# A change to a kernel

A Trainium2 kernel in Tile. Each change is traced through the code before it is run; then its result is given, and at the end why.

## The inputs

From the reference program:

~~~python
D_MODEL = 2048
BATCH = 1
SEQ = 512
DEPTH = 1
CHUNK = 64
Q_BLOCK = 128
D_MIX = D_MODEL
HGRN_WIDTH = D_MIX // 2
HGRN_DK = 128
HGRN_HEADS = HGRN_WIDTH // HGRN_DK
HGRN_DV = HGRN_WIDTH // HGRN_HEADS
FOX_WIDTH = D_MIX - HGRN_WIDTH
FOX_HEAD_DIM = 128
FOX_HEADS = FOX_WIDTH // FOX_HEAD_DIM
D_FF = ((8 * D_MODEL // 3 + 255) // 256) * 256
CONV_WIDTH = 3
EPS = 1e-6
FOX_GATE_BIAS_OFFSET = 2.0
IN_SIZES = (HGRN_HEADS * HGRN_DK, HGRN_HEADS * HGRN_DK, HGRN_WIDTH, HGRN_WIDTH,
            FOX_WIDTH, FOX_WIDTH, FOX_WIDTH, FOX_HEADS)
D_IN = sum(IN_SIZES)
kernel_name = "hymba_hgrn2_fox_convffn_block"
_drawn_inputs = setup_inputs
def setup_inputs(seed: int = 0) -> dict:
    key = jax.random.key(seed)
    ks = jax.random.split(key, 16)
    nrm = lambda k, shape, s: jax.random.normal(k, shape, jnp.float32) * s
    return {
        'x': nrm(ks[0], (BATCH, SEQ, D_MODEL), 1.0),
        'norm1_gain': 1.0 + nrm(ks[1], (DEPTH, D_MODEL), 0.02),
        'w_in': nrm(ks[2], (DEPTH, D_MODEL, D_IN), D_MODEL ** -0.5),
        'hgrn_lb_param': nrm(ks[3], (DEPTH + 1, HGRN_HEADS * HGRN_DK), 0.5),
        'hgrn_norm_gain': 1.0 + nrm(ks[4], (DEPTH, HGRN_DV), 0.02),
        'fox_gate_bias': FOX_GATE_BIAS_OFFSET + nrm(ks[5], (DEPTH, FOX_HEADS), 0.1),
        'w_out': nrm(ks[6], (DEPTH, D_MIX, D_MODEL), D_MIX ** -0.5),
        'norm2_gain': 1.0 + nrm(ks[7], (DEPTH, D_MODEL), 0.02),
        'w_ffn_gate': nrm(ks[8], (DEPTH, D_MODEL, D_FF), D_MODEL ** -0.5),
        'w_ffn_up': nrm(ks[9], (DEPTH, D_MODEL, D_FF), D_MODEL ** -0.5),
        'ffn_conv_w': nrm(ks[10], (DEPTH, CONV_WIDTH, D_FF), CONV_WIDTH ** -0.5),
        'ffn_conv_b': nrm(ks[11], (DEPTH, D_FF), 0.02),
        'w_ffn_down': nrm(ks[12], (DEPTH, D_FF, D_MODEL), D_FF ** -0.5),
        'final_norm_gain': 1.0 + nrm(ks[13], (D_MODEL,), 0.02),
    }
def setup_inputs(seed=0):
    import zlib
    import numpy as np
    out = dict(_drawn_inputs(seed))
    spreads = {}
    factors = {'norm1_gain': 2.73,
     'hgrn_norm_gain': 6.597,
     'fox_gate_bias': 3.868,
     'norm2_gain': 4.107,
     'ffn_conv_b': 6.111,
     'final_norm_gain': 2.776}
    for name, (base, spread) in spreads.items():
        noise = np.random.default_rng([zlib.crc32(name.encode()), seed]).standard_normal(out[name].shape)
        drawn = base * np.exp(spread * noise) if base else spread * noise
        out[name] = __import__('jax').numpy.asarray(drawn.astype(out[name].dtype))
    for name, factor in factors.items():
        out[name] = (out[name] * factor).astype(out[name].dtype)
    return out
~~~

## The kernel

This version passes the check below. Parts that the changes do not touch are left out, as marked.

~~~python
from contextlib import ExitStack
import concourse.bass as bass
import concourse.tile as tile
from concourse import mybir
from concourse._compat import with_exitstack
from concourse.masks import make_identity
F32 = mybir.dt.float32
F32R = mybir.dt.float32r
I32 = mybir.dt.int32
AF = mybir.ActivationFunctionType
ALU = mybir.AluOpType
AX = mybir.AxisListType
P = 128
T = 512
D = 2048
KT = D // P
NH = 8
FF = 5632
NF = FF // P
GF = 11
NG = NF // GF
EPS = 1e-6
SCALE = 128.0**-0.5
NEG = -1.0e30
RAW = 1024
PIECE = 512
NLATE = 4
ND = KT - NLATE
WOPEN = 4
FBW = 40
AHEAD = 2
WARM = 10
NPIECE_A = 72 * KT * P // PIECE
NPIECE_D = NF * KT * P // PIECE
QH = T // 2
KP = KT // 2
FORM = KP * P
LEAD = 2
DMA_SUMS = False
C_G1, C_G2, C_G3 = 0, 16, 32
C_LB = 48
C_HG = 64
C_CW = 65
C_CB = C_CW + 3 * NF
C_FB = C_CB + NF
N_C = C_FB + 1
@with_exitstack
def tile_hymba_block(ctx: ExitStack, tc: tile.TileContext, xT, wst, wgu, wdn, wfb, consts, out, out_t):
    nc = tc.nc
    v, s, pe, gp = nc.vector, nc.scalar, nc.tensor, nc.gpsimd
    pools = {}
    def opened(name, bufs, side="left", **kw):
        cm = tc.tile_pool(name=name, bufs=bufs, side=side, reuse_waits="tile", **kw)
        pools[name] = (cm, cm.__enter__())
        return pools[name][1]
    def closed(*names):
        for name in names:
            pools.pop(name)[0].__exit__(None, None, None)
    cp = opened("cp", 1)
    sm = opened("sm", 2)
    mm = opened("mm", 4, space=bass.MemoryType.PSUM)
    mx = opened("mx", 4, space=bass.MemoryType.PSUM)
    pa = opened("pa", 32)
    wr = opened("wr", 2)
    wp = opened("wp", 4)
    cm = opened("cm", 1, "right")
    po = opened("po", 34, "right")
    px = opened("px", 16, "right")
    def A(dt=F32):
        return pa.tile([P, T], dt, name="at", tag="a")
    def O(dt=F32, shape=(P, T)):
        return po.tile(list(shape), dt, name="ot", tag="o")
    def X():
        return px.tile([P, T], F32, name="xt", tag="x")
    def MM():
        return mm.tile([P, T], F32, name="mmt", tag="mm")
    def MX():
        return mx.tile([P, T], F32, name="mxt", tag="mx")
    def f32(ap):
        return ap.bitcast(F32)
    con = cp.tile([P, N_C], F32, name="con")
    s.dma_start(out=con, in_=consts)
    ones = cp.tile([P, P], F32, name="ones")
    gp.memset(ones, 1.0)
    lead = sm.tile([P, 1], F32, name="lead")
    s.activation(lead, ones[:, 0:1], AF.Copy)
    warm = MX()
    for _ in range(WARM):
        pe.matmul(warm[:, 0:P], lhsT=ones, rhs=ones, start=True, stop=True)
    ident = cp.tile([P, P], F32, name="ident")
    make_identity(nc, ident)
    onesd = cm.tile([P, P], F32R, name="onesd")
    gp.memset(f32(onesd), 1.0 / P)
    epst = cp.tile([P, 1], F32, name="epst")
    gp.memset(epst, EPS)
    causal = cm.tile([P, P], F32, name="causal")
    gp.memset(causal, 1.0)
    gp.affine_select(out=causal, in_=causal, compare_op=ALU.is_ge, fill=0.0, base=0,
                     pattern=[[1, P]], channel_multiplier=-1)
    cmask = cm.tile([P, P], F32, name="cmask")
    gp.memset(cmask, 0.0)
    gp.affine_select(out=cmask, in_=cmask, compare_op=ALU.is_ge, fill=NEG, base=0,
                     pattern=[[-1, P]], channel_multiplier=1)
    class Stream:
        def __init__(self, src, npiece, wr, wp):
            self.src, self.npiece, self.wr, self.wp = src, npiece, wr, wp
            self.n = 0
            self.made = 0
            self.parts = {}
            self.pool = None
        def make(self):
# ... lines 112 to 114 left out
            if roff == 0:
                self.raw = self.wr.tile([P, RAW], F32, name="raw", tag="raw")
# ... lines 117 to 119 left out
            if self.pool is None:
                hi = self.wp.tile([P, PIECE], F32R, name="whi", tag="whi")
                lo = self.wp.tile([P, PIECE], F32R, name="wlo", tag="wlo")
# ... lines 123 to 128 left out
        def piece(self, ahead):
            piece, off = divmod(self.n * P, PIECE)
            while self.made <= min(piece + ahead, self.npiece - 1):
                self.make()
            self.parts = {p: x for p, x in self.parts.items() if p >= piece}
            return *self.parts[piece], off
        def block(self, ahead=AHEAD):
            hi, lo, off = self.piece(ahead)
            self.n += 1
            return hi[:, off:off + P], lo[:, off:off + P]
        def four(self, ahead=AHEAD):
            hi, lo, _ = self.piece(ahead)
            self.n += 4
            return hi, lo
    ws = Stream(wst, NPIECE_A, wr, wp)
    side = []
    def run(e):
        while e[1] <= 0:
            n = next(e[0], None)
            if n is None:
                side.remove(e)
                break
            e[1] = n
    def start(gen):
        side.append([gen, 0])
        run(side[-1])
    def step():
        for e in list(side):
            e[1] -= 1
            run(e)
    def finish():
        while side:
            step()
    def mms(ps, blocks, hs, first=True, last=True, ts=slice(0, T)):
        n = len(blocks)
        for i, (k, a, b) in enumerate(blocks):
            xh, xl = hs[k]
            pe.matmul(ps, lhsT=a, rhs=xh[:, ts], start=(first and i == 0), stop=False)
            pe.matmul(ps, lhsT=a, rhs=xl[:, ts], start=False, stop=False)
            pe.matmul(ps, lhsT=b, rhs=xh[:, ts], start=False, stop=(last and i == n - 1))
    def unit(ps, ks, hs, first=True, last=True):
        for i, k in enumerate(ks):
            mms(ps, [(k, *ws.block())], hs, first and i == 0, last and i == len(ks) - 1)
            step()
    def split(src, new, scale=None):
        hi, lo = new(F32R), new(F32R)
        if scale is None:
            s.activation(hi, src, AF.Copy)
            v.tensor_tensor(lo, src, f32(hi), op=ALU.subtract)
        else:
            s.activation(hi, src, AF.Copy, scale=scale)
            v.scalar_tensor_tensor(lo, src, scale, f32(hi), op0=ALU.mult, op1=ALU.subtract)
        return hi, lo
    def square_acc(acc, src, first, eng=v):
        if first:
            s.activation(acc, src, AF.Square)
        else:
            sq = sm.tile([P, T], F32, name="sq", tag="sq")
            sq = sq[:, 0:src.shape[1]]
            s.activation(sq, src, AF.Square)
            eng.tensor_tensor(acc, acc, sq, op=ALU.add)
    def rms_stats(accs, put, gap=0):
        n = accs[0].shape[1]
        m = n // P
        if gap:
            yield gap
        st = MX()
        for i in range(m):
            for j, acc in enumerate(accs):
                pe.matmul(st[:, i:i + 1], lhsT=acc[:, i * P:(i + 1) * P], rhs=ones[:, 0:1],
                          start=(j == 0), stop=(j == len(accs) - 1))
        va = sm.tile([P, 4], F32, name="va")[:, 0:m]
        v.tensor_scalar(va, st[:, 0:m], 1.0 / D, EPS, op0=ALU.mult, op1=ALU.add)
        sd = sm.tile([P, 4], F32, name="sd")[:, 0:m]
        s.activation(sd, va, AF.Sqrt)
        r0 = sm.tile([P, 4], F32, name="r0")[:, 0:m]
        v.reciprocal(r0, sd)
        u = sm.tile([P, 4], F32, name="u")[:, 0:m]
        for i in range(m):
            r = r0[:, i:i + 1]
            v.tensor_scalar(u[:, i:i + 1], r, r, va[:, i:i + 1], op0=ALU.mult, op1=ALU.mult)
        v.tensor_scalar(u, u, -0.5, 1.5, op0=ALU.mult, op1=ALU.add)
        dg = sm.tile([P, T], F32, name="dg", tag="sq")[:, 0:n]
        for i in range(m):
            v.tensor_scalar(dg[:, i * P:(i + 1) * P], ident, u[:, i:i + 1], r0[:, i:i + 1],
                            op0=ALU.mult, op1=ALU.mult)
        if gap:
            yield gap
        bc = MX()
        pe.matmul(bc[:, 0:n], lhsT=ones, rhs=dg, start=True, stop=True)
        put(u, r0, bc[:, 0:n])
    hs = []
    acc1 = O()
    def load_x(k):
        xk = X()
        nc.sync.dma_start(out=xk, in_=xT[k * P:(k + 1) * P, :])
        hs.append(split(xk, A, con[:, C_G1 + k:C_G1 + k + 1]))
        return xk
    def v_unit(first=False):
        pss = [MM() for _ in range(4)]
        for k in range(KT):
# ... lines 230 to 242 left out
    def v_out(pss):
        vt = []
        for i in range(4):
            t = X()
            if i % 2 == 0:
                s.activation(t, pss[i], AF.Copy, scale=rt1[:, i:i + 1])
            else:
                v.tensor_scalar_mul(t, pss[i], rt1[:, i:i + 1])
            vt.append(t)
        return vt
    def v_out_split(pss):
        vt = []
        for i in range(3):
            hi = px.tile([P, T], F32R, name="xt", tag="x")
            s.activation(hi, pss[i], AF.Copy, scale=rt1[:, i:i + 1])
            lo = px.tile([P, T], F32R, name="xt", tag="x")
            v.scalar_tensor_tensor(lo, pss[i], rt1[:, i:i + 1], f32(hi), op0=ALU.mult, op1=ALU.subtract)
            vt.append((hi, lo))
        t = X()
        v.tensor_scalar_mul(t, pss[3], rt1[:, 3:4])
        vt.append(t)
        return vt
    rt1 = cp.tile([P, 4], F32, name="rt1")
    R = cp.tile([P, T], F32, name="R", tag="R")
    def put1(u, r0, bc):
        v.tensor_tensor(rt1, u, r0, op=ALU.mult)
        s.activation(R, bc, AF.Copy)
    def before(k):
        for j in range(max(2 * k - 1, 0), min(2 * k + 1, KT)):
            xs.append(load_x(j))
        if k == 12:
            start(rms_stats([acc1], put1, 7))
    def after(k):
        for j in range(max(2 * k - 8, 0), min(2 * k - 6, KT)):
            square_acc(acc1, xs[j], j == 0, gp)
# ... lines 278 to 280 left out
    lmx = cp.tile([P, NH], F32, name="lmx")
    v.tensor_tensor(lmx, lbp[:, 0, :], lbp[:, 1, :], op=ALU.max)
    le = cp.tile([P, 2, NH], F32, name="le")
# ... lines 284 to 288 left out
    lb = cp.tile([P, NH], F32, name="lb")
    v.tensor_tensor(lb, le[:, 0, :], lmx, op=ALU.mult)
    lc = cp.tile([P, NH], F32, name="lc")
    v.tensor_tensor(lc, le[:, 1, :], lmx, op=ALU.mult)
    nlc = cp.tile([P, NH], F32, name="nlc")
# ... lines 294 to 297 left out
    for nm in ("qm", "qi", "km", "ke"):
        scl[nm] = [cm.tile([P, 4, 2], F32, name=f"s{nm}{b}") for b in range(2)]
# ... lines 300 to 302 left out
    def until(st, name):
        while name not in st:
            yield 1
    def project(st, name):
        ps = MM()
        unit(ps, range(KT), hs)
        st[name] = ps
    def hgrn_mix(h, vt, st):
# ... lines 311 to 336 left out
        v.tensor_tensor(z, z, ei, op=ALU.mult)
        def scaled(src, sc):
            t = O()
            v.tensor_tensor(t.rearrange("p (c b t) -> p c b t", b=2, t=64),
                            src.rearrange("p (c b t) -> p c b t", b=2, t=64),
                            sc.unsqueeze(3).broadcast_to([P, 4, 2, 64]), op=ALU.mult)
            return t
# ... lines 344 to 351 left out
        at = O()
# ... lines 353 to 375 left out
        S = O()
# ... lines 377 to 389 left out
        parts = split(osq, O)
        yield 6
        pms = MX()
        for i, part in enumerate(parts):
# ... lines 394 to 403 left out
    def hgrn_gate(st):
        yield from until(st, "g")
        g = O()
        v.tensor_tensor(g, st["g"], R, op=ALU.mult)
        sg = O()
        s.activation(sg, g, AF.Sigmoid)
        v.tensor_tensor(g, g, sg, op=ALU.mult)
        st["gate"] = g
    def hgrn(h, vt):
        st = {}
        start(hgrn_gate(st))
        start(hgrn_mix(h, vt, st))
        for name in "zqg":
            project(st, name)
    sel = cm.tile([FBW, NH], F32R, name="sel")
    cq = cm.tile([P, 4, NH], F32, name="cq")
    wfs, c2 = [], []
    def gate_weights():
        gp.memset(f32(sel), 0.0)
        s.activation(sel[0:NH], ident[0:NH, 0:NH], AF.Copy)
        s.activation(sel[32:FBW], ident[32:FBW, 32:FBW], AF.Copy)
        for i in range(2):
            raw = sm.tile([P, 8, NH], F32, name="wf")
            gp.dma_start(out=raw, in_=wfb[:, 8 * i:8 * i + 8])
            wf = O(F32R, (P, 8, FBW))
            gp.memset(f32(wf), 0.0)
            s.activation(wf[:, :, 0:NH], raw, AF.Copy)
            v.tensor_tensor(wf[:, :, 32:FBW], raw, f32(wf[:, :, 0:NH]), op=ALU.subtract)
            wfs.append(wf)
    def O8():
        return O(F32, (NH, T))
# ... lines 435 to 456 left out
        s2 = O8()
        v.tensor_tensor(s2, ex, ex, op=ALU.mult)
# ... lines 459 to 483 left out
    def gates():
        pf = MM()
        for k in range(KT):
            for i in range(2):
                pe.matmul(pf[0:FBW], lhsT=wfs[k // 8][:, k % 8], rhs=hs[k][i],
                          start=(k == 0 and i == 0), stop=(k == KT - 1 and i == 1))
        start(gates_mix(pf))
# ... lines 491 to 498 left out
    def fox_mix(h, vt, st):
# ... lines 500 to 515 left out
        last = sm.tile([P, P], F32, name="last")
        def scores(i):
# ... lines 518 to 527 left out
            nm = sm.tile([P, 1], F32, name="nm")
            v.reduce_max(nm, t[:, 0:n], axis=AX.X, negate=True)
            rs = sm.tile([P, 1], F32, name="rs")
# ... lines 531 to 534 left out
        def turn(i, t):
            n = (i + 1) * P
            pp = MX()
            for j in range(i + 1):
                pe.transpose(pp[:, j * P:(j + 1) * P], t[:, j * P:(j + 1) * P], ident)
            for j in range(i + 1):
                src = pp[:, j * P:(j + 1) * P]
                if j == 3:
                    s.activation(last, src, AF.Copy)
                else:
                    cs = slice(i * P, n)
                    s.activation(pts[j][0][:, cs], src, AF.Copy)
                    v.tensor_tensor(pts[j][1][:, cs], src, f32(pts[j][0][:, cs]), op=ALU.subtract)
        yield 6
        ts = []
        for i in range(4):
            ts.append(scores(i))
            yield 3
            if i >= 1:
# ... lines 554 to 556 left out
        yield 5
        pout = MX()
        for j in range(3):
            hi, lo = vt[j]
            mms(pout[:, j * P:T], [(0, hi[:, vs], lo[:, vs])], [pts[j]], first=(j == 0), last=False,
                ts=slice(j * P, T))
        pe.matmul(pout[:, 3 * P:T], lhsT=vt[3][:, vs], rhs=last, start=False, stop=True)
        o = O()
        s.activation(o, pout, AF.Copy)
        oo[NH + h] = o
    def fox(h, vt):
        st = {}
        start(fox_mix(h, vt, st))
        for name in "kq":
            project(st, name)
    for half in range(2):
        vts = v_out_split(v_unit())
        for h in range(4 * half, 4 * half + 4):
            fox(h, vts)
    dr = opened("dr", 1, space=bass.MemoryType.DRAM)
    x1d = dr.tile([KT, P, T], F32, name="x1d")
    actd = dr.tile([NF, 2, P, T], F32, name="actd")
    os_ = {}
    pss = [MM() for _ in range(WOPEN)]
    for ps in pss:
        for k in range(KT - 1):
            if k not in os_:
                os_[k] = split(oo[k], A)
            unit(ps, [k], os_, first=(k == 0), last=False)
    finish()
    os_[KT - 1] = split(oo[KT - 1], A)
    closed("px", "po", "cm")
    tt = opened("tt", 1, "right")
    xr = opened("xr", 1, "right")
    NAMES = ("b11", "n2", "b21", "t3", "n1", "n4", "b22")
    forms = {n: [] for n in NAMES}
    acc2 = tt.tile([P, T], F32, name="acc2")
    def form(name, j, src):
        pool = tt if j < KP - 1 else tl
        hi = pool.tile([P, QH], F32R, name=f"{name}h{j}")
        lo = pool.tile([P, QH], F32R, name=f"{name}l{j}")
        s.activation(hi, src, AF.Copy)
        v.tensor_tensor(lo, src, f32(hi), op=ALU.subtract)
        forms[name].append((hi, lo))
    def pair_forms(j, ha, hb):
        b11, b12, b21, b22 = ha[:, 0:QH], ha[:, QH:T], hb[:, 0:QH], hb[:, QH:T]
        def temp():
            return xr.tile([P, QH], F32, name="tq", tag="tq", bufs=2)
        form("b11", j, b11)
        n1, n2 = temp(), temp()
        v.tensor_tensor(n1, b11, b12, op=ALU.subtract)
        v.scalar_tensor_tensor(n2, n1, -1.0, b22, op0=ALU.mult, op1=ALU.subtract)
        form("n1", j, n1)
        form("n2", j, n2)
        form("b21", j, b21)
        v.tensor_tensor(n2, n2, b21, op=ALU.add)
        form("n4", j, n2)
        t3 = temp()
        v.tensor_tensor(t3, b22, b12, op=ALU.subtract)
        form("t3", j, t3)
        form("b22", j, b22)
    hg = []
    def x1_out(d, ps):
        t = xr.tile([P, T], F32, name="xr", tag="xr")
        gp.dma_start(out=t, in_=xT[d * P:(d + 1) * P, :])
        v.tensor_tensor(t, t, ps, op=ALU.add)
        nc.sync.dma_start(out=x1d[d], in_=t)
        square_acc(acc2, t, d == 0)
        g = xr.tile([P, T], F32, name="hg", tag="hg", bufs=2)
        s.activation(g, t, AF.Copy, scale=con[:, C_G2 + d:C_G2 + d + 1])
        hg.append(g)
        if d % 2 and d < KT - 1:
            pair_forms(d // 2, hg[d - 1], hg[d])
    for d, ps in enumerate(pss):
        unit(ps, [KT - 1], os_, first=False)
        x1_out(d, ps)
    for d in range(WOPEN, KT):
        ps = MM()
        unit(ps, range(KT), os_)
        x1_out(d, ps)
    closed("wp", "wr", "pa")
    tl = opened("tl", 1)
    pair_forms(KP - 1, hg[-2], hg[-1])
    closed("xr")
    R2 = cp.tile([P, T], F32, name="R2", tag="R")
    nR2 = tl.tile([P, T], F32, name="nR2")
    def put2(u, r0, bc):
        s.activation(R2, bc, AF.Copy)
        s.activation(nR2, bc, AF.Copy, scale=-1.0)
    start(rms_stats([acc2], put2, 5))
    wf = opened("wf", 8)
    wh = opened("wh", LEAD + 2)
    gt = opened("gt", 1)
    ORDER = ("a11", "s2", "a12", "s3", "s1", "a22", "s4")
    raw = {}
    def W():
        return wf.tile([P, FORM], F32, name="wq", tag="wq")
    def load(f, name, q, q2=None):
        t = raw[f, name] = W()
        nc.sync.dma_start(out=t, in_=wgu[f, q])
        if q2 is not None:
            gp.dma_start(out=t, in_=wgu[f, q2], accum_op=ALU.add)
    def loads(f):
        if DMA_SUMS:
            load(f, "s1", 0, 1)
            load(f, "a11", 2)
            load(f, "s3", 0, 2)
            load(f, "a12", 3)
            load(f, "a22", 1)
        else:
            load(f, "a21", 0)
            load(f, "a22", 1)
            load(f, "a11", 2)
            load(f, "a12", 3)
    def add(f, name, x, y, into=None):
        t = raw[f, name] = W() if into is None else into
        v.tensor_tensor(t, raw[f, x], raw[f, y], op=ALU.add)
    def sums(f):
        if not DMA_SUMS:
            add(f, "s1", "a21", "a22")
            add(f, "s3", "a21", "a11", raw[f, "a21"])
        add(f, "s2", "s1", "a11")
    ready = {}
    def prepare(g):
        f, i = divmod(g, 7)
        if f >= NF:
            return
        if i == 0:
            sums(f)
            if f + 1 < NF:
                loads(f + 1)
        name = ORDER[i]
        if name == "s2":
            add(f, "s4", "s2", "a12")
        t = raw.pop((f, name))
        hi = wh.tile([P, FORM], F32R, name="fhi", tag="fhi")
        lo = wh.tile([P, FORM], F32R, name="flo", tag="flo")
        s.activation(hi, t, AF.Copy)
        v.tensor_tensor(lo, t, f32(hi), op=ALU.subtract)
        ready[g] = (hi, lo)
    def product(g, ps, first=True):
        prepare(g + LEAD)
        hi, lo = ready.pop(g)
        rhs = forms[NAMES[g % 7]]
        for j in range(KP):
            a, b = hi[:, j * P:(j + 1) * P], lo[:, j * P:(j + 1) * P]
            th, tl = rhs[j]
            kw = {"skip_group_check": not first}
            pe.matmul(ps, lhsT=a, rhs=th, start=(first and j == 0), stop=False, **kw)
            pe.matmul(ps, lhsT=a, rhs=tl, start=False, stop=False, **kw)
            pe.matmul(ps, lhsT=b, rhs=th, start=False, stop=(j == KP - 1), **kw)
            step()
    def half(pool):
        return pool.tile([P, QH], F32, name="pq", tag="mm" if pool is mm else "mx")
    def G(name, shape=(P, T), dt=F32):
        return gt.tile(list(shape), dt, name=name, tag=name)
    def glu(f):
        cw = con[:, C_CW + 3 * f:C_CW + 3 * f + 3]
        g = 7 * f
        L, H = slice(0, QH), slice(QH, T)
        x, y, z, w = half(mm), half(mx), half(mm), half(mx)
        p1, u2, u3 = (G(n, (P, QH)) for n in ("p1", "u2", "u3"))
        a, uu = G("a"), G("uu")
        product(g, x)
        s.activation(p1, x, AF.Copy)
        product(g + 1, y)
        v.tensor_tensor(u2, p1, y, op=ALU.add)
        product(g + 2, x, first=False)
        s.activation(a[:, L], x, AF.Copy)
        product(g + 3, y, first=False)
        v.tensor_tensor(u3, p1, y, op=ALU.add)
        product(g + 4, z)
        v.tensor_tensor(uu[:, H], u3, z, op=ALU.add)
        product(g + 5, w)
        v.tensor_tensor(uu[:, L], u3, w, op=ALU.subtract)
        product(g + 6, z, first=False)
        v.tensor_tensor(a[:, H], u2, z, op=ALU.add)
        v.tensor_tensor(a, a, R2, op=ALU.mult)
        t = G("t")
        s.activation(t, a, AF.Identity, scale=cw[:, 2:3], bias=con[:, C_CB + f:C_CB + f + 1])
        v.scalar_tensor_tensor(t[:, 1:T], a[:, 0:T - 1], cw[:, 1:2], t[:, 1:T], op0=ALU.mult, op1=ALU.add)
        v.scalar_tensor_tensor(t[:, 2:T], a[:, 0:T - 2], cw[:, 0:1], t[:, 2:T], op0=ALU.mult, op1=ALU.add)
        v.tensor_tensor(uu, uu, nR2, op=ALU.mult)
        s.activation(t, t, AF.Silu)
        v.tensor_tensor(uu, uu, t, op=ALU.mult)
        hi, lo = G("ah", dt=F32R), G("al", dt=F32R)
        s.activation(hi, uu, AF.Copy)
        v.tensor_tensor(lo, uu, f32(hi), op=ALU.subtract)
        for i, part in enumerate((hi, lo)):
            nc.sync.dma_start(out=actd[f, i], in_=f32(part))
    loads(0)
    for g in range(LEAD):
        prepare(g)
    for f in range(NF):
        glu(f)
    closed("gt", "wh", "wf", "tl", "tt")
    wr = opened("wr", 3)
    wp = opened("wp", 4)
    pq = opened("pq", 81, "right")
    ws = Stream(wdn, NPIECE_D, wr, wp)
    def O(dt=F32, shape=(P, T)):
        return pq.tile(list(shape), dt, name="ot", tag="q")
    A = X = O
    def acts_of(f):
        parts = (O(F32R), O(F32R))
        for i, part in enumerate(parts):
            gp.dma_start(out=f32(part), in_=actd[f, i])
        return parts
    acts = [acts_of(f) for f in range(GF)]
    x1 = []
    for d in range(KT):
        t = X()
        gp.dma_start(out=t, in_=x1d[d])
        x1.append(t)
    for g in range(NG - 1):
        nxt = []
        for d in range(KT):
            ps = MX()
            unit(ps, range(GF), acts)
            v.tensor_tensor(x1[d], x1[d], ps, op=ALU.add)
            if d < GF:
                nxt.append(acts_of((g + 1) * GF + d))
        acts = nxt
    x1t, g3 = [], O()
    def turn_late():
        dg = sm.tile([P, T], F32, name="dg", tag="sq")
        for j in range(NLATE):
            v.tensor_scalar_mul(dg[:, j * P:(j + 1) * P], ident, con[:, C_G3 + ND + j:C_G3 + ND + j + 1])
        for i in range(4):
            pt = MX()
            for j in range(NLATE):
                pe.transpose(pt[:, j * P:(j + 1) * P], x1[ND + j][:, i * P:(i + 1) * P], ident)
            t = O()
            s.activation(t, pt, AF.Copy)
            x1t.append(t)
            yield 3
        pg = MX()
        pe.matmul(pg, lhsT=ones, rhs=dg, start=True, stop=True)
        s.activation(g3, pg, AF.Copy)
    start(turn_late())
    acc3 = O()
    for d in range(ND):
        ps = MX()
        unit(ps, range(GF), acts)
        v.tensor_tensor(x1[d], x1[d], ps, op=ALU.add)
        square_acc(acc3, x1[d], d == 0)
        if d == ND - 2:
            ws.pool = O
    late = [ws.four() for _ in range(GF)]
    part = sm.tile([P, 4], F32, name="part")
    def sums3():
        yield 5
        st = MX()
        for i in range(4):
            pe.matmul(st[:, i:i + 1], lhsT=acc3[:, i * P:(i + 1) * P], rhs=ones[:, 0:1], start=True, stop=True)
        v.tensor_scalar(part, st[:, 0:4], 1.0 / D, EPS, op0=ALU.mult, op1=ALU.add)
    def gained(i):
        ys = {}
        for d in range(0, ND, 4):
            ys[d] = A().rearrange("p (j t) -> p j t", j=4)
            for j in range(4):
                s.activation(ys[d][:, j], x1[d + j][:, i * P:(i + 1) * P], AF.Copy,
                             scale=con[:, C_G3 + d + j:C_G3 + d + j + 1])
        return ys
    def norm(i, ps, ys, gap):
        ts = slice(i * P, (i + 1) * P)
        z = x1t[i]
        v.tensor_tensor(z, z, ps, op=ALU.add)
        sq = A()
        va, sd, r, u = (sm.tile([P, 1], F32, name=n, tag=n) for n in ("va", "sd", "r0", "u"))
        s.activation(sq, z, AF.Square, accum_out=va)
        v.tensor_scalar(va, va, 1.0 / D, part[:, i:i + 1], op0=ALU.mult, op1=ALU.add)
        s.activation(sd, va, AF.Sqrt)
        v.reciprocal(r, sd)
        v.tensor_scalar(u, r, r, va, op0=ALU.mult, op1=ALU.mult)
        v.tensor_scalar(u, u, -0.5, 1.5, op0=ALU.mult, op1=ALU.add)
        dg = sm.tile([P, P], F32, name="dg", tag="sq")
        v.tensor_scalar(dg, ident, u, r, op0=ALU.mult, op1=ALU.mult)
        v.tensor_tensor(u, u, r, op=ALU.mult)
        v.scalar_tensor_tensor(z, z, u, g3, op0=ALU.mult, op1=ALU.mult)
        nc.sync.dma_start(out=out_t[ts, :], in_=z)
        if gap:
            yield gap
        bc = MX()[:, 0:P]
        pe.matmul(bc, lhsT=ones, rhs=dg, start=True, stop=True)
        for d, y in ys.items():
            v.tensor_tensor(y, y, bc.unsqueeze(1).broadcast_to([P, 4, P]), op=ALU.mult)
            nc.sync.dma_start(out=out[d * P:(d + 4) * P, ts].rearrange("(j p) t -> p j t", p=P), in_=y)
    start(sums3())
    for i in range(4):
        ys = gained(i)
        ps = MX()
        for k, (hi, lo) in enumerate(late):
            xh, xl = (x[:, i * P:(i + 1) * P] for x in acts[k])
            pe.matmul(ps, lhsT=xh, rhs=hi, start=(k == 0), stop=False)
            pe.matmul(ps, lhsT=xl, rhs=hi, start=False, stop=False)
            pe.matmul(ps, lhsT=xh, rhs=lo, start=False, stop=(k == GF - 1))
            step()
        start(norm(i, ps, ys, 6 if i < 3 else 0))
    finish()
    closed("pq", "wp", "wr", "dr", "mx", "mm", "sm", "cp")
def _weights(w_in, w_out, w_gate, w_up, w_down):
    import numpy as np
    def cols(w, c0, n):
        return w[:, c0:c0 + n].reshape(-1, P, n).transpose(1, 0, 2).reshape(P, -1)
    W = 1024
    parts = []
    for half in range(2):
        parts.append(cols(w_in, 2 * W + half * 512, 512))
        for h in range(4 * half, 4 * half + 4):
            parts += [cols(w_in, c * W + h * P, P) for c in (1, 0, 3)]
    for half in range(2):
        parts.append(cols(w_in, 6 * W + half * 512, 512))
        for h in range(4 * half, 4 * half + 4):
            parts += [cols(w_in, c * W + h * P, P) for c in (5, 4)]
    last = D - P
    parts += [cols(w_out[:last], d * P, P) for d in range(WOPEN)]
    parts += [cols(w_out[last:], d * P, P) for d in range(WOPEN)]
    parts += [cols(w_out, d * P, P) for d in range(WOPEN, KT)]
    head, parts = parts, []
    for g in range(NG):
        rows = w_down[g * GF * P:(g + 1) * GF * P]
        nd = KT if g + 1 < NG else ND
        parts += [cols(rows, d * P, P) for d in range(nd)]
        parts += [cols(rows, nd * P, D - nd * P)] if nd < KT else []
    def rows_of(parts):
        n = sum(p.shape[1] for p in parts) // RAW
        flat = np.concatenate(parts, axis=1)
        return np.ascontiguousarray(flat.reshape(P, n, RAW).transpose(1, 0, 2))
    wgu = np.stack([w.reshape(KP, 2, P, NF, P).transpose(3, 1, 2, 0, 4) for w in (w_up, w_gate)], axis=1)
    return rows_of(head), np.ascontiguousarray(wgu.reshape(NF, 4, P, FORM)), rows_of(parts)
def kernel(**inputs):
    import numpy as np
    import concourse.bacc as bacc
    from concourse.bass_utils import run_bass_kernel_spmd
    a = {k: np.asarray(x) for k, x in inputs.items()}
    w_in = a["w_in"][0]
    wst, wgu, wdn = _weights(w_in, a["w_out"][0], a["w_ffn_gate"][0], a["w_ffn_up"][0], a["w_ffn_down"][0])
    arrays = {
        "xT": np.ascontiguousarray(a["x"][0].T),
        "wst": wst, "wgu": wgu, "wdn": wdn,
        "wfb": np.ascontiguousarray(w_in[:, 7168:7176].reshape(KT, P, NH).transpose(1, 0, 2)),
    }
    con = np.zeros((P, N_C), np.float32)
    con[:, C_G1:C_G1 + 16] = a["norm1_gain"][0].reshape(KT, P).T
    con[:, C_G2:C_G2 + 16] = a["norm2_gain"][0].reshape(KT, P).T
    con[:, C_G3:C_G3 + 16] = a["final_norm_gain"].reshape(KT, P).T
    con[:, C_LB:C_LB + 16] = a["hgrn_lb_param"].reshape(2, NH, P).transpose(2, 0, 1).reshape(P, 16)
    con[:, C_HG] = a["hgrn_norm_gain"][0]
    con[:, C_CW:C_CW + 3 * NF] = a["ffn_conv_w"][0].reshape(3, NF, P).transpose(2, 1, 0).reshape(P, 3 * NF)
    con[:, C_CB:C_CB + NF] = a["ffn_conv_b"][0].reshape(NF, P).T
    con[0:NH, C_FB] = a["fox_gate_bias"][0]
    arrays["consts"] = con
    nc = bacc.Bacc("TRN2", target_bir_lowering=False, num_devices=1)
    aps = [nc.dram_tensor(n, arrays[n].shape, F32, kind="ExternalInput").ap() for n in ("xT", "wst", "wgu", "wdn", "wfb", "consts")]
    y = nc.dram_tensor("yT", (ND * P, T), F32, kind="ExternalOutput").ap()
    yt = nc.dram_tensor("y", (T, NLATE * P), F32, kind="ExternalOutput").ap()
    with tile.TileContext(nc) as tc:
        tile_hymba_block(tc, *aps, y, yt)
    r = run_bass_kernel_spmd(nc, [arrays], core_ids=[0])
    return np.concatenate([r.results[0]["yT"].T, r.results[0]["y"]], axis=1)[None]
~~~

## The check

Each version is built for the chip and then run in the instruction-level simulator with its race detector on. The run must end, and the outputs must be finite and agree with the reference within bounds. A version can fail by a data race, a semaphore race, a deadlock, NaN or inf, wrong values, a read of memory that it has not written, or a refusal by the build. The simulator fills memory that was never written with NaN and refuses most reads of bytes that still belong to an earlier tile. Tile gives a tile its slot at its first write; tiles of one tag take their slots in the order in which the code first writes them, while other ready work may be reordered; a deadlock over slots is found when the kernel is built.

## Change 1, to the kernel above

~~~diff
--- before.py
+++ after.py
@@ -17,8 +17,6 @@
 NH = 8
 FF = 5632
 NF = FF // P
-GF = 11
-NG = NF // GF
 EPS = 1e-6
 SCALE = 128.0**-0.5
 NEG = -1.0e30
@@ -31,12 +29,13 @@
 AHEAD = 2
 WARM = 10
 NPIECE_A = 72 * KT * P // PIECE
-NPIECE_D = NF * KT * P // PIECE
 QH = T // 2
 KP = KT // 2
-FORM = KP * P
 LEAD = 2
-DMA_SUMS = False
+FL = 4
+NPIECE_D = FL * KT * P // PIECE
+CHUNKS = (7, 7, 6)
+NPAIR = sum(CHUNKS)
 C_G1, C_G2, C_G3 = 0, 16, 32
 C_LB = 48
 C_HG = 64
@@ -45,7 +44,7 @@
 C_FB = C_CB + NF
 N_C = C_FB + 1
 @with_exitstack
-def tile_hymba_block(ctx: ExitStack, tc: tile.TileContext, xT, wst, wgu, wdn, wfb, consts, out, out_t):
+def tile_hymba_block(ctx: ExitStack, tc: tile.TileContext, xT, wst, wgu, wd7, wdn, wfb, consts, out, out_t):
     nc = tc.nc
     v, s, pe, gp = nc.vector, nc.scalar, nc.tensor, nc.gpsimd
     pools = {}
@@ -575,7 +574,8 @@
             fox(h, vts)
     dr = opened("dr", 1, space=bass.MemoryType.DRAM)
     x1d = dr.tile([KT, P, T], F32, name="x1d")
-    actd = dr.tile([NF, 2, P, T], F32, name="actd")
+    actd = dr.tile([FL, 2, P, T], F32, name="actd")
+    formd = dr.tile([7, NPAIR, 2, P, QH], F32, name="formd")
     os_ = {}
     pss = [MM() for _ in range(WOPEN)]
     for ps in pss:
@@ -589,32 +589,40 @@
     tt = opened("tt", 1, "right")
     xr = opened("xr", 1, "right")
     NAMES = ("b11", "n2", "b21", "t3", "n1", "n4", "b22")
-    forms = {n: [] for n in NAMES}
-    acc2 = tt.tile([P, T], F32, name="acc2")
-    def form(name, j, src):
-        pool = tt if j < KP - 1 else tl
-        hi = pool.tile([P, QH], F32R, name=f"{name}h{j}")
-        lo = pool.tile([P, QH], F32R, name=f"{name}l{j}")
-        s.activation(hi, src, AF.Copy)
-        v.tensor_tensor(lo, src, f32(hi), op=ALU.subtract)
-        forms[name].append((hi, lo))
-    def pair_forms(j, ha, hb):
-        b11, b12, b21, b22 = ha[:, 0:QH], ha[:, QH:T], hb[:, 0:QH], hb[:, QH:T]
-        def temp():
-            return xr.tile([P, QH], F32, name="tq", tag="tq", bufs=2)
-        form("b11", j, b11)
+    BUFS = 2 * max(CHUNKS)
+    acc2 = tt.tile([P, T], F32, name="acc2", tag="acc")
+    def T7(name):
+        return tt.tile([P, QH], F32R, name=name, tag=name, bufs=BUFS)
+    def seven(b, temp, put):
+        (b11, b12), (b21, b22) = b
+        put("b11", b11)
         n1, n2 = temp(), temp()
         v.tensor_tensor(n1, b11, b12, op=ALU.subtract)
         v.scalar_tensor_tensor(n2, n1, -1.0, b22, op0=ALU.mult, op1=ALU.subtract)
-        form("n1", j, n1)
-        form("n2", j, n2)
-        form("b21", j, b21)
+        put("n1", n1)
+        put("n2", n2)
+        put("b21", b21)
         v.tensor_tensor(n2, n2, b21, op=ALU.add)
-        form("n4", j, n2)
+        put("n4", n2)
         t3 = temp()
         v.tensor_tensor(t3, b22, b12, op=ALU.subtract)
-        form("t3", j, t3)
-        form("b22", j, b22)
+        put("t3", t3)
+        put("b22", b22)
+    def halves(a, b):
+        return [[t[:, 0:QH], t[:, QH:T]] for t in (a, b)]
+    hforms = {n: [] for n in NAMES}
+    def pair_forms(j, ha, hb):
+        def temp():
+            return xr.tile([P, QH], F32, name="tq", tag="tq", bufs=2)
+        def put(name, src):
+            if j < max(CHUNKS):
+                hi, lo = T7(name), T7(name)
+            else:
+                hi, lo = (tl.tile([P, QH], F32R, name=f"{name}{x}") for x in "hl")
+            s.activation(hi, src, AF.Copy)
+            v.tensor_tensor(lo, src, f32(hi), op=ALU.subtract)
+            hforms[name].append((hi, lo))
+        seven(halves(ha, hb), temp, put)
     hg = []
     def x1_out(d, ps):
         t = xr.tile([P, T], F32, name="xr", tag="xr")
@@ -638,98 +646,120 @@
     tl = opened("tl", 1)
     pair_forms(KP - 1, hg[-2], hg[-1])
     closed("xr")
+    wf = opened("wf", 7, "right")
+    wh = opened("wh", LEAD + 2, "right")
     R2 = cp.tile([P, T], F32, name="R2", tag="R")
-    nR2 = tl.tile([P, T], F32, name="nR2")
+    nR2 = tt.tile([P, T], F32, name="nR2", tag="acc")
     def put2(u, r0, bc):
         s.activation(R2, bc, AF.Copy)
         s.activation(nR2, bc, AF.Copy, scale=-1.0)
     start(rms_stats([acc2], put2, 5))
-    wf = opened("wf", 8)
-    wh = opened("wh", LEAD + 2)
     gt = opened("gt", 1)
     ORDER = ("a11", "s2", "a12", "s3", "s1", "a22", "s4")
-    raw = {}
-    def W():
-        return wf.tile([P, FORM], F32, name="wq", tag="wq")
-    def load(f, name, q, q2=None):
-        t = raw[f, name] = W()
-        nc.sync.dma_start(out=t, in_=wgu[f, q])
-        if q2 is not None:
-            gp.dma_start(out=t, in_=wgu[f, q2], accum_op=ALU.add)
-    def loads(f):
-        if DMA_SUMS:
-            load(f, "s1", 0, 1)
-            load(f, "a11", 2)
-            load(f, "s3", 0, 2)
-            load(f, "a12", 3)
-            load(f, "a22", 1)
-        else:
-            load(f, "a21", 0)
-            load(f, "a22", 1)
-            load(f, "a11", 2)
-            load(f, "a12", 3)
-    def add(f, name, x, y, into=None):
-        t = raw[f, name] = W() if into is None else into
-        v.tensor_tensor(t, raw[f, x], raw[f, y], op=ALU.add)
-    def sums(f):
-        if not DMA_SUMS:
-            add(f, "s1", "a21", "a22")
-            add(f, "s3", "a21", "a11", raw[f, "a21"])
-        add(f, "s2", "s1", "a11")
-    ready = {}
-    def prepare(g):
-        f, i = divmod(g, 7)
-        if f >= NF:
-            return
-        if i == 0:
-            sums(f)
-            if f + 1 < NF:
-                loads(f + 1)
-        name = ORDER[i]
-        if name == "s2":
-            add(f, "s4", "s2", "a12")
-        t = raw.pop((f, name))
-        hi = wh.tile([P, FORM], F32R, name="fhi", tag="fhi")
-        lo = wh.tile([P, FORM], F32R, name="flo", tag="flo")
-        s.activation(hi, t, AF.Copy)
-        v.tensor_tensor(lo, t, f32(hi), op=ALU.subtract)
-        ready[g] = (hi, lo)
-    def product(g, ps, first=True):
-        prepare(g + LEAD)
-        hi, lo = ready.pop(g)
-        rhs = forms[NAMES[g % 7]]
-        for j in range(KP):
-            a, b = hi[:, j * P:(j + 1) * P], lo[:, j * P:(j + 1) * P]
-            th, tl = rhs[j]
+    L, H = slice(0, QH), slice(QH, T)
+    class Seven:
+        def __init__(self):
+            self.units = []
+            self.raw = {}
+            self.ready = {}
+            self.at = 0
+        def add(self, src, n, dma_sums):
+            self.units.append((src, n, dma_sums))
+        def tile(self, u, name):
+            t = self.raw[u, name] = wf.tile([P, self.units[u][1] * P], F32, name="wq", tag="wq")
+            return t
+        def loads(self, u):
+            src, n, dma_sums = self.units[u]
+            def load(name, q, q2=None):
+                t = self.tile(u, name)
+                nc.sync.dma_start(out=t, in_=src[q])
+                if q2 is not None:
+                    gp.dma_start(out=t, in_=src[q2], accum_op=ALU.add)
+            if dma_sums:
+                load("s1", 0, 1)
+                load("a11", 2)
+                load("s3", 0, 2)
+                load("a12", 3)
+                load("a22", 1)
+            else:
+                for q, name in enumerate(("a21", "a22", "a11", "a12")):
+                    load(name, q)
+        def sum(self, u, name, x, y, into=None):
+            if into is None:
+                t = self.tile(u, name)
+            else:
+                t = self.raw[u, name] = self.raw.pop((u, into))
+            x, y = (t if n == into else self.raw[u, n] for n in (x, y))
+            v.tensor_tensor(t, x, y, op=ALU.add)
+        def prepare(self, g):
+            u, i = divmod(g, 7)
+            if u >= len(self.units):
+                return
+            if i == 0:
+                if u == 0:
+                    self.loads(0)
+                if not self.units[u][2]:
+                    self.sum(u, "s1", "a21", "a22")
+                    self.sum(u, "s3", "a21", "a11", into="a21")
+                self.sum(u, "s2", "s1", "a11")
+                self.sum(u, "s4", "s2", "a12")
+                if u + 1 < len(self.units):
+                    self.loads(u + 1)
+            t = self.raw.pop((u, ORDER[i]))
+            n = self.units[u][1] * P
+            hi = wh.tile([P, n], F32R, name="fhi", tag="fhi")
+            lo = wh.tile([P, n], F32R, name="flo", tag="flo")
+            s.activation(hi, t, AF.Copy)
+            v.tensor_tensor(lo, t, f32(hi), op=ALU.subtract)
+            self.ready[g] = (hi, lo)
+        def product(self, ps, forms, first=True):
+            g = self.at
+            self.at += 1
+            for x in range(g + LEAD + 1):
+                if x >= g and x not in self.ready:
+                    self.prepare(x)
+            hi, lo = self.ready.pop(g)
+            rhs = forms[NAMES[g % 7]]
+            n = self.units[g // 7][1]
             kw = {"skip_group_check": not first}
-            pe.matmul(ps, lhsT=a, rhs=th, start=(first and j == 0), stop=False, **kw)
-            pe.matmul(ps, lhsT=a, rhs=tl, start=False, stop=False, **kw)
-            pe.matmul(ps, lhsT=b, rhs=th, start=False, stop=(j == KP - 1), **kw)
-            step()
+            for j in range(n):
+                a, b = hi[:, j * P:(j + 1) * P], lo[:, j * P:(j + 1) * P]
+                th, tl_ = rhs[j]
+                pe.matmul(ps, lhsT=a, rhs=th, start=(first and j == 0), stop=False, **kw)
+                pe.matmul(ps, lhsT=a, rhs=tl_, start=False, stop=False, **kw)
+                pe.matmul(ps, lhsT=b, rhs=th, start=False, stop=(j == n - 1), **kw)
+                step()
+    sv = Seven()
+    for f in range(NF):
+        sv.add([wgu[f, q] for q in range(4)], KP, True)
+    at = 0
+    for n in CHUNKS:
+        for m in range(KP):
+            sv.add([wd7[m, q, :, at * P:(at + n) * P] for q in range(4)], n, False)
+        at += n
     def half(pool):
         return pool.tile([P, QH], F32, name="pq", tag="mm" if pool is mm else "mx")
-    def G(name, shape=(P, T), dt=F32):
-        return gt.tile(list(shape), dt, name=name, tag=name)
+    def G(name, shape=(P, T), dt=F32, **kw):
+        return gt.tile(list(shape), dt, name=name, tag=name, **kw)
+    uus = []
     def glu(f):
         cw = con[:, C_CW + 3 * f:C_CW + 3 * f + 3]
-        g = 7 * f
-        L, H = slice(0, QH), slice(QH, T)
         x, y, z, w = half(mm), half(mx), half(mm), half(mx)
         p1, u2, u3 = (G(n, (P, QH)) for n in ("p1", "u2", "u3"))
-        a, uu = G("a"), G("uu")
-        product(g, x)
+        a, uu = G("a"), G("uu", bufs=2)
+        sv.product(x, hforms)
         s.activation(p1, x, AF.Copy)
-        product(g + 1, y)
+        sv.product(y, hforms)
         v.tensor_tensor(u2, p1, y, op=ALU.add)
-        product(g + 2, x, first=False)
+        sv.product(x, hforms, first=False)
         s.activation(a[:, L], x, AF.Copy)
-        product(g + 3, y, first=False)
+        sv.product(y, hforms, first=False)
         v.tensor_tensor(u3, p1, y, op=ALU.add)
-        product(g + 4, z)
+        sv.product(z, hforms)
         v.tensor_tensor(uu[:, H], u3, z, op=ALU.add)
-        product(g + 5, w)
+        sv.product(w, hforms)
         v.tensor_tensor(uu[:, L], u3, w, op=ALU.subtract)
-        product(g + 6, z, first=False)
+        sv.product(z, hforms, first=False)
         v.tensor_tensor(a[:, H], u2, z, op=ALU.add)
         v.tensor_tensor(a, a, R2, op=ALU.mult)
         t = G("t")
@@ -739,44 +769,79 @@
         v.tensor_tensor(uu, uu, nR2, op=ALU.mult)
         s.activation(t, t, AF.Silu)
         v.tensor_tensor(uu, uu, t, op=ALU.mult)
-        hi, lo = G("ah", dt=F32R), G("al", dt=F32R)
-        s.activation(hi, uu, AF.Copy)
-        v.tensor_tensor(lo, uu, f32(hi), op=ALU.subtract)
-        for i, part in enumerate((hi, lo)):
-            nc.sync.dma_start(out=actd[f, i], in_=f32(part))
-    loads(0)
-    for g in range(LEAD):
-        prepare(g)
+        if f >= 2 * NPAIR:
+            hi, lo = G("ah", dt=F32R), G("al", dt=F32R)
+            s.activation(hi, uu, AF.Copy)
+            v.tensor_tensor(lo, uu, f32(hi), op=ALU.subtract)
+            for i, part in enumerate((hi, lo)):
+                nc.sync.dma_start(out=actd[f - 2 * NPAIR, i], in_=f32(part))
+            return
+        uus.append(uu)
+        if f % 2 == 0:
+            return
+        def put(name, src):
+            hi, lo = G("of", (P, QH), F32R, bufs=6), G("of", (P, QH), F32R, bufs=6)
+            s.activation(hi, src, AF.Copy)
+            v.tensor_tensor(lo, src, f32(hi), op=ALU.subtract)
+            for i, part in enumerate((hi, lo)):
+                nc.sync.dma_start(out=formd[NAMES.index(name), f // 2, i], in_=f32(part))
+        seven(halves(*uus), lambda: G("tq", (P, QH), bufs=2), put)
+        uus.clear()
     for f in range(NF):
         glu(f)
-    closed("gt", "wh", "wf", "tl", "tt")
-    wr = opened("wr", 3)
-    wp = opened("wp", 4)
-    pq = opened("pq", 81, "right")
+    closed("gt", "tl")
+    xp = opened("xp", 1)
+    gt = opened("gt", 1)
+    x1 = []
+    at = 0
+    for c, n in enumerate(CHUNKS):
+        dforms = {}
+        for i, name in enumerate(NAMES):
+            dforms[name] = []
+            for p in range(at, at + n):
+                parts = (T7(name), T7(name))
+                for k, part in enumerate(parts):
+                    nc.sync.dma_start(out=f32(part), in_=formd[i, p, k])
+                dforms[name].append(parts)
+        at += n
+        for m in range(KP):
+            if c == 0:
+                for d in (2 * m, 2 * m + 1):
+                    x1.append(xp.tile([P, T], F32, name=f"x1_{d}"))
+                    gp.dma_start(out=x1[d], in_=x1d[d])
+            xe, xo = x1[2 * m], x1[2 * m + 1]
+            x, y, z, w = half(mm), half(mx), half(mm), half(mx)
+            p1, u2, u3 = (G(n_, (P, QH)) for n_ in ("p1", "u2", "u3"))
+            sv.product(x, dforms)
+            s.activation(p1, x, AF.Copy)
+            sv.product(y, dforms)
+            v.tensor_tensor(u2, p1, y, op=ALU.add)
+            v.tensor_tensor(xe[:, H], xe[:, H], u2, op=ALU.add)
+            sv.product(x, dforms, first=False)
+            v.tensor_tensor(xe[:, L], xe[:, L], x, op=ALU.add)
+            sv.product(y, dforms, first=False)
+            v.tensor_tensor(u3, p1, y, op=ALU.add)
+            xv = xo.rearrange("p (b t) -> p b t", b=2)
+            v.tensor_tensor(xv, xv, u3.unsqueeze(1).broadcast_to([P, 2, QH]), op=ALU.subtract)
+            sv.product(z, dforms)
+            v.tensor_tensor(xo[:, H], xo[:, H], z, op=ALU.subtract)
+            sv.product(w, dforms)
+            v.tensor_tensor(xo[:, L], xo[:, L], w, op=ALU.add)
+            sv.product(z, dforms, first=False)
+            v.tensor_tensor(xe[:, H], xe[:, H], z, op=ALU.add)
+    closed("gt", "wh", "wf", "tt")
+    wr = opened("wr", 3, "right")
+    wp = opened("wp", 4, "right")
+    pq = opened("pq", 44, "right")
     ws = Stream(wdn, NPIECE_D, wr, wp)
     def O(dt=F32, shape=(P, T)):
         return pq.tile(list(shape), dt, name="ot", tag="q")
-    A = X = O
-    def acts_of(f):
-        parts = (O(F32R), O(F32R))
-        for i, part in enumerate(parts):
-            gp.dma_start(out=f32(part), in_=actd[f, i])
-        return parts
-    acts = [acts_of(f) for f in range(GF)]
-    x1 = []
-    for d in range(KT):
-        t = X()
-        gp.dma_start(out=t, in_=x1d[d])
-        x1.append(t)
-    for g in range(NG - 1):
-        nxt = []
-        for d in range(KT):
-            ps = MX()
-            unit(ps, range(GF), acts)
-            v.tensor_tensor(x1[d], x1[d], ps, op=ALU.add)
-            if d < GF:
-                nxt.append(acts_of((g + 1) * GF + d))
-        acts = nxt
+    A = O
+    acts = []
+    for f in range(FL):
+        acts.append((O(F32R), O(F32R)))
+        for i, part in enumerate(acts[-1]):
+            nc.sync.dma_start(out=f32(part), in_=actd[f, i])
     x1t, g3 = [], O()
     def turn_late():
         dg = sm.tile([P, T], F32, name="dg", tag="sq")
@@ -797,15 +862,15 @@
     acc3 = O()
     for d in range(ND):
         ps = MX()
-        unit(ps, range(GF), acts)
+        unit(ps, range(FL), acts)
         v.tensor_tensor(x1[d], x1[d], ps, op=ALU.add)
         square_acc(acc3, x1[d], d == 0)
         if d == ND - 2:
             ws.pool = O
-    late = [ws.four() for _ in range(GF)]
+    late = [ws.four() for _ in range(FL)]
     part = sm.tile([P, 4], F32, name="part")
     def sums3():
-        yield 5
+        yield 2
         st = MX()
         for i in range(4):
             pe.matmul(st[:, i:i + 1], lhsT=acc3[:, i * P:(i + 1) * P], rhs=ones[:, 0:1], start=True, stop=True)
@@ -850,11 +915,11 @@
             xh, xl = (x[:, i * P:(i + 1) * P] for x in acts[k])
             pe.matmul(ps, lhsT=xh, rhs=hi, start=(k == 0), stop=False)
             pe.matmul(ps, lhsT=xl, rhs=hi, start=False, stop=False)
-            pe.matmul(ps, lhsT=xh, rhs=lo, start=False, stop=(k == GF - 1))
+            pe.matmul(ps, lhsT=xh, rhs=lo, start=False, stop=(k == FL - 1))
             step()
         start(norm(i, ps, ys, 6 if i < 3 else 0))
     finish()
-    closed("pq", "wp", "wr", "dr", "mx", "mm", "sm", "cp")
+    closed("pq", "wp", "wr", "xp", "dr", "mx", "mm", "sm", "cp")
 def _weights(w_in, w_out, w_gate, w_up, w_down):
     import numpy as np
     def cols(w, c0, n):
@@ -874,27 +939,29 @@
     parts += [cols(w_out[last:], d * P, P) for d in range(WOPEN)]
     parts += [cols(w_out, d * P, P) for d in range(WOPEN, KT)]
     head, parts = parts, []
-    for g in range(NG):
-        rows = w_down[g * GF * P:(g + 1) * GF * P]
-        nd = KT if g + 1 < NG else ND
-        parts += [cols(rows, d * P, P) for d in range(nd)]
-        parts += [cols(rows, nd * P, D - nd * P)] if nd < KT else []
+    rows = w_down[2 * NPAIR * P:]
+    parts += [cols(rows, d * P, P) for d in range(ND)]
+    parts += [cols(rows, ND * P, D - ND * P)]
     def rows_of(parts):
         n = sum(p.shape[1] for p in parts) // RAW
         flat = np.concatenate(parts, axis=1)
         return np.ascontiguousarray(flat.reshape(P, n, RAW).transpose(1, 0, 2))
     wgu = np.stack([w.reshape(KP, 2, P, NF, P).transpose(3, 1, 2, 0, 4) for w in (w_up, w_gate)], axis=1)
-    return rows_of(head), np.ascontiguousarray(wgu.reshape(NF, 4, P, FORM)), rows_of(parts)
+    wgu = np.ascontiguousarray(wgu.reshape(NF, 4, P, KP * P))
+    wd7 = w_down[:2 * NPAIR * P].reshape(NPAIR, 2, P, KP, 2, P)
+    wd7 = np.stack([wd7[:, k, :, :, d] for d in (1, 0) for k in (0, 1)])
+    wd7 = np.ascontiguousarray(wd7.transpose(3, 0, 2, 1, 4).reshape(KP, 4, P, NPAIR * P))
+    return rows_of(head), wgu, wd7, rows_of(parts)
 def kernel(**inputs):
     import numpy as np
     import concourse.bacc as bacc
     from concourse.bass_utils import run_bass_kernel_spmd
     a = {k: np.asarray(x) for k, x in inputs.items()}
     w_in = a["w_in"][0]
-    wst, wgu, wdn = _weights(w_in, a["w_out"][0], a["w_ffn_gate"][0], a["w_ffn_up"][0], a["w_ffn_down"][0])
+    wst, wgu, wd7, wdn = _weights(w_in, a["w_out"][0], a["w_ffn_gate"][0], a["w_ffn_up"][0], a["w_ffn_down"][0])
     arrays = {
         "xT": np.ascontiguousarray(a["x"][0].T),
-        "wst": wst, "wgu": wgu, "wdn": wdn,
+        "wst": wst, "wgu": wgu, "wd7": wd7, "wdn": wdn,
         "wfb": np.ascontiguousarray(w_in[:, 7168:7176].reshape(KT, P, NH).transpose(1, 0, 2)),
     }
     con = np.zeros((P, N_C), np.float32)
@@ -908,7 +975,7 @@
     con[0:NH, C_FB] = a["fox_gate_bias"][0]
     arrays["consts"] = con
     nc = bacc.Bacc("TRN2", target_bir_lowering=False, num_devices=1)
-    aps = [nc.dram_tensor(n, arrays[n].shape, F32, kind="ExternalInput").ap() for n in ("xT", "wst", "wgu", "wdn", "wfb", "consts")]
+    aps = [nc.dram_tensor(n, arrays[n].shape, F32, kind="ExternalInput").ap() for n in ("xT", "wst", "wgu", "wd7", "wdn", "wfb", "consts")]
     y = nc.dram_tensor("yT", (ND * P, T), F32, kind="ExternalOutput").ap()
     yt = nc.dram_tensor("y", (T, NLATE * P), F32, kind="ExternalOutput").ap()
     with tile.TileContext(nc) as tc:
~~~

### Trace

1. Hunks in order.
   - Constants: `GF`, `NG`, `FORM` and `DMA_SUMS` go. `FL = 4`, `CHUNKS = (7, 7, 6)` and `NPAIR = 20` arrive; `NPIECE_D` becomes 16.
   - DRAM: `actd` shrinks to 4 entries; `formd` is `[7, 20, 2, P, QH]`.
   - Forms: per-name tags in `tt` with 14 bufs; j=7 forms go in `tl`; `acc2` and `nR2` share tag "acc".
   - Pools: `wf` (7) and `wh` (4 per tag) move right.
   - `Seven` replaces `loads`/`sums`/`prepare`/`product`, with DMA accumulation for the 44 gate/up units.
   - `glu` writes seven forms per pair to `formd`; "uu" gets 2 bufs, "of" 6, "tq" 2.
   - A new down-projection loop updates `x1` in `xp`.
   - Tail: `pq` has 44 slots, `FL` replaces `GF`, and `sums3` yields 2.
   - Host: `wd7` and a shorter `wdn`.

2. Host layout. `wgu` orders q as up/k0, up/k1, gate/k0, gate/k1, which are a21, a22, a11, a12. `wd7[:, k, :, :, d] for d in (1, 0) for k in (0, 1)` gives (d1,k0), (d1,k1), (d0,k0), (d0,k1), the same names. The stack is (4, 20, 128, 8, 128) and `transpose(3, 0, 2, 1, 4)` gives (8, 4, 128, 20, 128), reshaped to the slice `wd7[m, q, :, at*P:(at+n)*P]`. Chunks cover pairs 0-6, 7-13, 14-19. Rows 0-5119 are here and 512 remain for `wdn`, four blocks. The layouts agree.

3. Is the recombination right for the down product? In `glu`, row 1 is L = x, H = u2 + z; row 2 before `nR2` is L = u3 - w, H = u3 + z, then negated. The new loop does `xe[L] += x`, `xe[H] += u2` and later `+= z`, `xo -= u3` on both halves, `xo[H] -= z` and `xo[L] += w`. These are the same forms with the sign absorbed. x1[2m] is d=0 and x1[2m+1] is d=1. The z read for `xo[H]` precedes the second z product in code. Values match.

4. Does `Seven` hand out each operand once? First product: g=0, x = 0, 1, 2, each prepared; prepare(0) loads unit 0, forms s2 and s4, then loads unit 1. At g=1 only x=3 is missing. At g=299 (unit 42, i=5) x=301 starts unit 43. The last g is 7·68-1 = 475; x=476, 477 return at `u >= len(self.units)`. In the non-DMA branch s1 reads a21 first, then `into="a21"` pops it and writes a21+a11 in place as s3. All seven names in `ORDER` exist when popped.

5. Can `wf` with 7 slots jam? A DMA unit writes s1, a11, s3, a12, a22, then s2, s4: seven. The next unit's five loads need the releases by the splits of a11, s2, a12, s3, s1; its s2 and s4 take the slots of a22 and s4. Those splits need `wh` slots, freed by earlier products (4 bufs, at most g..g+2 ready). Down units use a21, a22, a11, a12, s1, s2, s4: seven again, with four loads.
   At a chunk border: loads(53) is issued at prepare(364) and needs splits 364-367, whose `wh` slots come from products through 363. None needs the chunk 1 forms, which wait for product 363 or earlier. No cycle.

6. DMA sums: `load("s1", 0, 1)` writes q0 through SP, then adds q1 from GpSimd. The Trainium skill's page "DMA: Bandwidth & Descriptors" allows accumulation only on GpSimd and warns that an accumulate beside another access of the same bytes loses writes unless the first DMA's semaphore is waited for. Both DMAs name the same tile `t`, so Tile orders that write-after-write with a semaphore. s1 = a21+a22 and s3 = a21+a11 are the required sums. The row of 1024 elements is under that page's CCE count of 2048.

7. Form tags. j = 0..6 use 14 tiles per tag, equal to `BUFS`; j=7 uses `tl`, opened before `pair_forms(KP - 1, ...)`. Chunk 0's first writes wait for the last gate/up readers of each tag, which were issued earlier. Chunks need 14, 14, 12. `hforms` has 8 entries for n=8 and `dforms` 7 or 6 for n. `formd` indices f//2 reach 19; each entry is written in `glu` before it is read, and both name one DRAM tile.

8. Is `nR2` over `acc2` early? `nR2`'s first write is in `put2`, after both gaps of 5; the last `acc2` matmuls are emitted before the second gap. `glu(0)` reads R2 after 56 steps. The slot is free in time.

9. `gt` in `glu`. "tq": n1, n2, then t3 needs n1's slot, whose readers (n2 and put "n1") precede it. "uu": two tiles, both read by `seven` before `glu(f+1)`'s first write. "of": each pair is released by its own store. For f = 40..43 the early branch uses `ah`/`al` and `actd[0..3]`.

10. Space at the peak. `tt` 98+2 KiB, `tl` 14, `wf` 28, `wh` 32; `gt` = 3 + 2 + 4 + 2 + 6 + 2 + 4 = 23 KiB. That is 199 KiB. Recheck of the sum: 100+14+28+32+23 = 197 KiB = 201728 bytes. Printed `cp`: con 992, ones and ident 1024, R 2048, small tiles 256, so 4320. Printed `sm`: sq 4096, last 1024, wf 512, small ones 512, so 6144. Total 212192 against about 212,800 bytes; about 600 are left. Before the change this stage took 193 KiB, so its growth is 4 KiB. Small tiles in the left-out parts could eat this margin, but no printed line exceeds it. The thin margin stays a risk.

11. Later space and pool order. After `closed("gt", "tl")` the left stack is cp, sm, xp, gt; right is tt, wf, wh: 160+32+3 = 195 KiB. `xp` writes over `tl` bytes wait by `reuse_waits="tile"`. Closing wh, wf, tt follows the stack.

12. Tail stream. 12·4 = 48 blocks are pieces 0-11 and `late` takes 12-15: 16 in all. At d=10 `made` reaches piece 12, so piece 12 sits in `wp` and 13-15 in `O`; nothing later asks `wp` for a slot. `pq` use: acts 8, x1t 4, g3, acc3, late 6, ys 12, sq 4 = 36 of 44.

13. Tail timing with 4 steps per i. `sums3` resumes at step 2, before `norm(0)` reads `part` at step 4: written first. "sq" has 2 slots: norm(0) starts after i=0, norm(1) 4 steps later, norm(2) at 8, while norm(0)'s matmul on `dg` is emitted at 6; norm(3) at 12 follows norm(1)'s at 10. `turn_late` emits `pg` at its step 12, inside the unit of d=2, before that d's `square_acc`; `g3` is ready for `norm`.

14. Operands: `xv` and `u3.unsqueeze(1).broadcast_to([P, 2, QH])` are both [P, 2, 256] in SBUF. Each other VectorE op takes at most one PSUM input. PSUM halves sit in four-slot tags, and `skip_group_check` covers the resumed groups as in `glu`; only x, y, z resume, each alone in its bank, so its bits survive.

15. Weighing: no certain fault appears. The riskiest new access is the accumulating load into `t`, closed by both DMAs naming the same tile; beside it stands the SBUF peak with about 600 bytes left among printed tiles. The forecast is a pass, with a build refusal for space as the main alternative.

Verdict before the run: it passes the check (chance of passing: 77 in 100).

### Result

The version passed the check. It also gave the right result on a Trainium2 chip.

## Why change 1 passed

A near version deadlocked:

~~~text
DeadlockException: Deadlock detected!
Tile wq_7621 (needed by I-7622, InstTensorTensor from kernel.py::693) is waiting for a slot of tag 'wq' (without tag= or offset=, a tile's tag is its name) of pool 'wf' (bufs=7); all of that tag's slots are held by wq_7599, wq_7603, wq_7605, wq_7608, wq_7610, wq_7613, wq_7615.
If the tiles on a line above must be live at the same time, raise bufs= for their tag or give some of them another tag.
  line 982, in kernel: with tile.TileContext(nc) as tc:
~~~

From that version to this one:

~~~diff
--- before.py
+++ after.py
@@ -703,8 +703,7 @@
                     self.sum(u, "s3", "a21", "a11", into="a21")
                 self.sum(u, "s2", "s1", "a11")
+                self.sum(u, "s4", "s2", "a12")
                 if u + 1 < len(self.units):
                     self.loads(u + 1)
-            if i == 1:
-                self.sum(u, "s4", "s2", "a12")
             t = self.raw.pop((u, ORDER[i]))
             n = self.units[u][1] * P
@@ -872,5 +871,5 @@
     part = sm.tile([P, 4], F32, name="part")
     def sums3():
-        yield 5
+        yield 2
         st = MX()
         for i in range(4):
~~~

The easiest place to break is tag `wq` with `bufs=7`. A gate/up unit keeps five loaded tiles plus `s2` and `s4`. The line that keeps it right is `self.sum(u, "s4", "s2", "a12")` before `self.loads(u + 1)`: `s4` takes the seventh slot. The next five loads then reuse the slots of a11, s2, a12, s3 and s1 as their splits finish.

The near version wrote `s4` under `if i == 1:`, after the loads. Six tiles stand, then five loads come first in the tag's order. They take the free slot and those of a11, s3, s1 and a22. `s2` and `a12` cannot go, because `s4` still has to read them, so `s4` finds seven slots held by 2 + 5 tiles. The message fits: a tensor-tensor, I-7622, needs `wq_7621`. Counting one id per tile and per instruction, the holders are likely unit 0's `a12` (7599) and `s2` (7603) and unit 1's five loads (7605, 7608, 7610, 7613, 7615). The deciding rule, slots handed out in first-write order within a tag, is given with the check; the message shows its effect. The near version produced no program for a chip.

The near version's `yield 5` would resume after `norm` for i = 0 reads `part` at step 4; not run.

The trace in hindsight. Steps 4 and 5 decided it: `s2` and `s4` before the next loads, seven live tiles, and each later tile matched to a split that frees it. Step 13 also closed the order of `part`, the other line that differs. Step 10 first says "That is 199 KiB"; the true sum, corrected in that step, is 100 + 14 + 28 + 32 + 23 = 197. Its space total counted only printed tiles; the build settles that the kernel fits. Step 5's "No cycle" counts slots only and leaves out queue order at the chunk border; the pass settles that for the build made. The chip run settles the accumulating loads of step 6 for that run.

To carry over. When a rotating pool gets prefetch loads and derived tiles under one tag, list the tag's first writes in code order and check that no tile waits behind loads while its own sources hold the slots it needs.
